# A change to a kernel

A Trainium2 kernel in Tile. Each change is traced through the code before it is run; then its result is given, and at the end why.

## The inputs

From the reference program:

~~~python
D_MODEL = 1024
BATCH = 1
SEQ = 256
DEPTH = 1
D_RNN = 1024
RNN_BLOCKS = 16
RNN_BW = D_RNN // RNN_BLOCKS
CONV_W = 4
LRU_C = 8.0
N_HEADS = 16
N_KV = 4
HEAD_DIM = 64
GROUP = N_HEADS // N_KV
WINDOW = 128
BLOCK_Q = 128
Q_DIM = N_HEADS * HEAD_DIM
KV_DIM = N_KV * HEAD_DIM
N_EXPERTS = 32
TOP_K = 4
D_FF = 1024
SWIGLU_LIMIT = 7.0
SWIGLU_ALPHA = 1.702
MOE_BLOCK = 128
EPS = 1e-6
SPLITS = (D_RNN, D_RNN, Q_DIM, KV_DIM, KV_DIM, D_MODEL, D_MODEL)
D_IN = sum(SPLITS)
kernel_name = "hybrid_rglru_swa_sink_moe_block"
_drawn_inputs = setup_inputs
def setup_inputs(seed: int = 0) -> dict:
    key = jax.random.key(seed)
    ks = jax.random.split(key, 24)
    f32 = jnp.float32
    L = DEPTH
    def nrm(k, shape, scale):
        return jax.random.normal(k, shape, f32) * scale
    def gain(k, shape):
        return 1.0 + 0.05 * jax.random.normal(k, shape, f32)
    u = jax.random.uniform(ks[12], (L, D_RNN), f32, 0.9, 0.999)
    sig = u ** (1.0 / LRU_C)
    rg_lambda = jnp.log(sig) - jnp.log1p(-sig)
    return {
        "x": nrm(ks[0], (BATCH, SEQ, D_MODEL), 1.0),
        "c": nrm(ks[1], (BATCH, D_MODEL), 1.0),
        "w_ada": nrm(ks[2], (L, D_MODEL, 6 * D_MODEL), 0.5 * D_MODEL ** -0.5),
        "b_ada": nrm(ks[3], (L, 6 * D_MODEL), 0.02),
        "norm_pre_mix": gain(ks[4], (L, D_MODEL)),
        "norm_post_mix": gain(ks[5], (L, D_MODEL)),
        "norm_pre_ffn": gain(ks[6], (L, D_MODEL)),
        "norm_post_ffn": gain(ks[7], (L, D_MODEL)),
        "w_in": nrm(ks[8], (L, D_MODEL, D_IN), D_MODEL ** -0.5),
        "b_in": nrm(ks[9], (L, D_IN), 0.02),
        "conv_w": nrm(ks[10], (L, CONV_W, D_RNN), CONV_W ** -0.5),
        "conv_b": nrm(ks[11], (L, D_RNN), 0.02),
        "rg_w_a": nrm(ks[13], (L, RNN_BLOCKS, RNN_BW, RNN_BW), RNN_BW ** -0.5),
        "rg_b_a": nrm(ks[14], (L, D_RNN), 0.02),
        "rg_w_x": nrm(ks[15], (L, RNN_BLOCKS, RNN_BW, RNN_BW), RNN_BW ** -0.5),
        "rg_b_x": nrm(ks[16], (L, D_RNN), 0.02),
        "rg_lambda": rg_lambda,
        "attn_sinks": nrm(ks[17], (L, N_HEADS), 0.5),
        "w_o_rnn": nrm(ks[18], (L, D_RNN, D_MODEL), D_RNN ** -0.5),
        "w_o_attn": nrm(ks[19], (L, Q_DIM, D_MODEL), Q_DIM ** -0.5),
        "w_out": nrm(ks[20], (L, D_MODEL, D_MODEL), D_MODEL ** -0.5),
        "router_w": nrm(ks[21], (L, D_MODEL, N_EXPERTS), D_MODEL ** -0.5),
        "router_b": nrm(ks[22], (L, N_EXPERTS), 0.01),
        "moe_w1": nrm(jax.random.fold_in(ks[23], 0), (L, N_EXPERTS, D_MODEL, 2 * D_FF), D_MODEL ** -0.5),
        "moe_b1": nrm(jax.random.fold_in(ks[23], 1), (L, N_EXPERTS, 2 * D_FF), 0.02),
        "moe_w2": nrm(jax.random.fold_in(ks[23], 2), (L, N_EXPERTS, D_FF, D_MODEL), D_FF ** -0.5),
        "moe_b2": nrm(jax.random.fold_in(ks[23], 3), (L, N_EXPERTS, D_MODEL), 0.02),
    }
def setup_inputs(seed=0):
    import zlib
    import numpy as np
    out = dict(_drawn_inputs(seed))
    spreads = {}
    factors = {'norm_post_ffn': 4.123,
     'rg_b_a': 8.0,
     'rg_b_x': 8.0,
     'attn_sinks': 4.331,
     'router_b': 3.359,
     'moe_b1': 8.0,
     'moe_b2': 8.0}
    for name, (base, spread) in spreads.items():
        noise = np.random.default_rng([zlib.crc32(name.encode()), seed]).standard_normal(out[name].shape)
        drawn = base * np.exp(spread * noise) if base else spread * noise
        out[name] = __import__('jax').numpy.asarray(drawn.astype(out[name].dtype))
    for name, factor in factors.items():
        out[name] = (out[name] * factor).astype(out[name].dtype)
    return out
~~~

## The kernel

This version passes the check below. Parts that the changes do not touch are left out, as marked.

~~~python
import math
from contextlib import ExitStack
import concourse.bass as bass
import concourse.tile as tile
from concourse import mybir
from concourse._compat import with_exitstack
F32 = mybir.dt.float32
F32R = mybir.dt.float32r
I32 = mybir.dt.int32
AF = mybir.ActivationFunctionType
OP = mybir.AluOpType
AX = mybir.AxisListType
ENG = mybir.EngineType
P = 128
D = 1024
S = 256
KC = D // P
# ... lines 18 to 31 stand in the diff
BIG = 3.0e38
VEC = {}
_o = 0
for _n, _w in (("b_ada", 48), ("n_pre_mix", 8), ("n_post_mix", 8), ("n_pre_ffn", 8), ("n_post_ffn", 8),
               ("b_xr", 8), ("b_gr", 8), ("b_q", 8), ("b_k", 2), ("b_ga_r", 8), ("b_ga_a", 8),
               ("cw0", 8), ("cw1", 8), ("cw2", 8), ("cw3", 8), ("cb", 8), ("rba", 8), ("rbx", 8), ("lam", 8)):
    VEC[_n] = (_o, _w)
    _o += _w
NVEC = _o
ROWS = {"v": (0, 256), "sink": (256, 16), "rb": (272, 32)}
NROW = 304
@with_exitstack
def tile_hybrid_block(ctx: ExitStack, tc: tile.TileContext, x_in, c, vecs, rows, w_ada, w_g1, w_qk, w_v, w_gate,
                      w_bd, w_or, w_oa, w_o, w_router, w1, b1, w2, b2, out):
    nc = tc.nc
    consts = ctx.enter_context(tc.tile_pool(name="consts", bufs=1))
    big = ctx.enter_context(tc.tile_pool(name="big", bufs=1))
    ring = ctx.enter_context(tc.tile_pool(name="ring", bufs=RING))
    sm = ctx.enter_context(tc.tile_pool(name="sm", bufs=2))
    psum = ctx.enter_context(tc.tile_pool(name="psum", bufs=1, space=bass.MemoryType.PSUM))
    before_experts = ExitStack()
    tmp = before_experts.enter_context(tc.tile_pool(name="tmp", bufs=5))
    ctx.enter_context(tc.manual_schedule())
    def wtile(src, shape, queue=nc.sync):
        t = ring.tile([P] + list(shape), F32, name="w", tag="w")
        queue.dma_start(out=t, in_=src)
        return t
    def rtile(shape, name):
        return ring.tile([P] + list(shape), F32, name=name, tag="w")
    def t2(shape=(512,), parts=P, name="t2"):
        return tmp.tile([parts] + list(shape), F32, name=name, tag="t2")
    def bank(tag, shape=(512,), parts=P):
        return psum.tile([parts] + list(shape), F32, name="bank_" + tag, tag=tag, bufs={"p": 3, "a": 5}[tag])
    x = big.tile([P, 2, D], F32, name="x", tag="x")
    cs = rtile((2, D), "cs")
    cb, sc_ = cs[:, 0], cs[:, 1]
    nc.sync.dma_start(out=cb, in_=bass.AP(tensor=c.tensor, offset=c.offset, ap=[[0, P], [1, D]]))
    for t in range(2):
        nc.sync.dma_start(out=x[:, t], in_=x_in[:, t])
    wada = [ring.tile([P, 2, D], F32, name="w", tag="w")]
    for n in range(2):
        nc.sync.dma_start(out=wada[0][:, n], in_=w_ada[0, :, n])
    vec = tmp.tile([P, NVEC], F32, name="vec", bufs=1)
    nc.scalar.dma_start(out=vec, in_=vecs)
    def v(name, j=None):
        o, w = VEC[name]
        return vec[:, o:o + w] if j is None else vec[:, o + j:o + j + 1]
    small = consts.tile([P, 8], F32, name="small")
# ... lines 80 to 83 left out
    b = bank("p")
    for _ in range(WARM):
        nc.tensor.matmul(b, zero[:, :P], zero, start=True, stop=True)
    diff = t2((P,), name="diff")
    nc.gpsimd.iota(diff, pattern=[[1, P]], base=0, channel_multiplier=-1, allow_small_or_imprecise_dtypes=True)
    ident = consts.tile([P, P], F32, name="ident")
    nc.vector.tensor_scalar(ident, diff, 0.0, None, op0=OP.is_equal)
    iota = consts.tile([P, S], F32, name="iota")
    nc.gpsimd.iota(iota, pattern=[[1, S]], base=0, channel_multiplier=0, allow_small_or_imprecise_dtypes=True)
    nd = t2((P + S,), name="nd")
    nd0, nd1 = nd[:, :P], nd[:, P:]
    nc.gpsimd.iota(nd0, pattern=[[1, P]], base=0, channel_multiplier=-1, allow_small_or_imprecise_dtypes=True)
    nc.gpsimd.affine_select(out=nd0, in_=nd0, pattern=[[-1, P]], compare_op=OP.is_ge, fill=NEG, base=0,
                            channel_multiplier=1)
    nc.gpsimd.iota(nd1, pattern=[[1, S]], base=-P, channel_multiplier=-1, allow_small_or_imprecise_dtypes=True)
    nc.gpsimd.affine_select(out=nd1, in_=nd1, pattern=[[-1, S]], compare_op=OP.is_ge, fill=NEG, base=P,
                            channel_multiplier=1)
    nc.gpsimd.affine_select(out=nd1, in_=nd1, pattern=[[1, S]], compare_op=OP.is_ge, fill=NEG, base=-1,
                            channel_multiplier=-1)
# ... lines 103 to 109 left out
    nc.vector.scalar_tensor_tensor(junk[:, 1], x[:, 1], 1.0, x[:, 1], op0=OP.mult, op1=OP.mult,
                                   accum_out=ssq[:, 1:2])
    def ada_dot(wt, n, j):
        nc.vector.scalar_tensor_tensor(wt[:, n], wt[:, n], 1.0, sc_, op0=OP.mult, op1=OP.mult,
                                       accum_out=ada[:, j:j + 1])
    rt = sm.tile([P, 2], F32, name="rs")
    nc.scalar.activation(rt, ssq, AF.Sqrt, bias=eps, scale=1.0 / D)
# ... lines 117 to 133 left out
    o_, _ = VEC["b_ada"]
# ... lines 135 to 139 left out
    def split(w, pool=True, mid=lambda: None):
        hi, lo = [ring.tile([P, 2 * D], F32R, name=n_, tag="w") for n_ in ("hi", "lo")]
# ... lines 142 to 177 left out
    for k in range(KC):
# ... lines 179 to 184 left out
        wt = rtile((2048,), "w")
# ... lines 186 to 194 left out
        if k < PLAIN:
            for f in range(16):
                nc.tensor.matmul(g1(f), wt[:, f * P:(f + 1) * P], hT[k], start=k == 0 and f % 2 == 0, stop=False,
                                 skip_group_check=True)
# ... lines 199 to 214 left out
    def mm_pair(w, z, mid, late=False):
        b = bank("p", (2, S))
        turns = [(n, i, k) for n in range(2) for i in range(3) for k in range(KC)]
        if late:
            turns.sort(key=lambda t: t[2])
        for j, (n, i, k) in enumerate(turns):
# ... lines 221 to 223 left out
            nc.tensor.matmul(b[:, n], w[n][m][:, k * P:(k + 1) * P], z[l][:, k],
                             start=k == 0 and i == 0 and (n == 0 or not late), stop=k == KC - 1 and i == 2,
                             skip_group_check=True)
# ... lines 227 to 245 left out
    def ev_gate(i, b):
        if i % 4 == 0:
            mgate[i // 4] = big.tile([P, KC, S], F32, name="mgate", tag="A" if i >= 4 else "sgr")
        for n in range(2):
            f = 2 * (i % 4) + n
            nc.scalar.activation(mgate[i // 4][:, f], b[:, n], AF.Tanh, scale=0.5,
                                 bias=v("b_ga_r" if i >= 4 else "b_ga_a", f))
# ... lines 253 to 274 left out
    def rnn_mm(u):
        xc = xcs[u]
        ba, bx = bank("a", (2, S)), bank("a", (2, S))
        for n in range(2):
            f = 2 * u + n
            for i, b in enumerate((ba, bx)):
                for h in range(2):
                    hs = slice(h * 64, (h + 1) * 64)
                    nc.tensor.matmul(b[hs, n], wbd[hs, i, f], xc[hs, n], start=True, stop=True)
        return ba, bx
    def rnn_gates(u, bb):
        _, r_, i_, a_ = unit(u)
# ... lines 287 to 299 left out
        nc.scalar.activation(z, z, AF.Sigmoid, scale=2.0 * math.sqrt(2.0 / math.pi))
# ... lines 301 to 334 left out
    def att_mm(pr, st):
        blk, gs = STEPS[st]
        n = P * (blk + 1)
        bb = [bank("a", (len(gs), n)) for _ in range(2)]
        for i, g in enumerate(gs):
            for half in range(2):
                hs = slice(half * 64, (half + 1) * 64)
# ... lines 342 to 368 left out
    def att_exp(pr, half):
        if half == 0:
            nc.scalar.activation(ess[pr], ess[pr], AF.Exp)
        for blk, gs in STEPS:
            t = att_tile(pr, half, blk, gs[0])
            for i, g in enumerate(gs):
                h = half * 4 + g
                nc.scalar.activation(t[:, i], t[:, i], AF.Exp, bias=nms[pr][:, blk, h:h + 1],
                                     accum_out=dens[pr][:, blk, h:h + 1])
# ... lines 378 to 399 left out
    def att_apply(pr, blk):
        o = bank("a", (4, P))
        for kb in range(blk + 1):
            for half in range(2):
                kv = pr * 2 + half
                nc.tensor.matmul(o[half * 64:(half + 1) * 64], vv[:, kb, kv * 64:(kv + 1) * 64], pTs[kb, half],
                                 start=kb == 0, stop=kb == blk)
        if not ya:
            ya.append(big.tile([P, KC, S], F32R, name="ya", tag="q"))
            ya.append(ring.tile([P, KC, S], F32R, name="ya", tag="w"))
        hi, lo = [t[:, pr * 4:pr * 4 + 4, blk * P:(blk + 1) * P] for t in ya]
        nc.scalar.activation(hi, o, AF.Copy)
        nc.vector.tensor_tensor(lo, o, hi, op=OP.subtract)
# ... lines 413 to 415 left out
    order = [(E // 2 + i) % E for i in range(E)]
    w_in_, whl, w1_first = {}, {}, []
    rest = [*range(8, 12), *range(16, 20), *range(12, 16), *range(20, 24)]
# ... lines 419 to 476 left out
    def merge_a(i, b):
        c_ = slice(2 * i, 2 * i + 2)
        nc.vector.scalar_tensor_tensor(mg[:, c_], mgate[0][:, c_], 1.0, b, op0=OP.add, op1=OP.mult)
    def merge_r(i, b):
        if not mgp:
            mgp.extend(big.tile([P, KC, S], F32R, name="mgp", tag=tag) for tag in ("sgr", "gr"))
        c_ = slice(2 * i, 2 * i + 2)
        t = t2((2, S))
        nc.vector.scalar_tensor_tensor(t, mgate[1][:, c_], 1.0, b, op0=OP.add, op1=OP.mult)
        nc.vector.tensor_tensor(mg[:, c_], mg[:, c_], t, op=OP.add)
        nc.scalar.activation(mgp[0][:, c_], mg[:, c_], AF.Copy)
        nc.vector.tensor_tensor(mgp[1][:, c_], mg[:, c_], mgp[0][:, c_], op=OP.subtract)
# ... lines 489 to 491 left out
    for i in range(22):
        if i == 14:
            mg = big.tile([P, KC, S], F32, name="mg", tag="h")
        mid, after = PLAN.get(i, ("", ""))
        step(i, evac[i], lambda: run(mid))
        if i == 0:
            for f in range(8):
                b_ = g1b[4 + f // 2][:, (f % 2) * S:(f % 2 + 1) * S]
                nc.vector.tensor_scalar(gr[:, f], b_, v("b_gr", f), None, op0=OP.add)
        run(after)
    nc.vector.tensor_tensor(ada[:, 16:48], ada[:, 16:48], vec[:, o_ + 16:o_ + 48], op=OP.add)
    gm, a2, gf, sh2 = ada[:, 16:24], ada[:, 32:40], ada[:, 40:48], ada[:, 24:32]
    nc.vector.tensor_tensor(gm, gm, v("n_post_mix"), op=OP.mult)
    nc.vector.scalar_tensor_tensor(a2, a2, 1.0, v("n_pre_ffn"), op0=OP.add, op1=OP.mult)
    nc.vector.tensor_tensor(gf, gf, v("n_post_ffn"), op=OP.mult)
    def spread(dst, col):
        for i in range(2):
            b = bank("p")
            for n in range(4):
                k = 4 * i + n
                nc.tensor.transpose(b[:, n * P:(n + 1) * P], col[:, k:k + 1].to_broadcast([P, P]), ident)
            nc.scalar.activation(dst(i), b, AF.Copy)
    rws = big.tile([P, 2, D], F32, name="rws", tag="h")
    b2s = [big.tile([E, 512], F32, name="b2s", tag=tag) for tag in ("k", "v")]
    for i in range(2):
        nc.scalar.dma_start(out=b2s[i], in_=b2[:, i * 512:(i + 1) * 512])
    b1t, b1r = [t2() for _ in range(2)], consts.tile([P, 2, 512], F32R, name="b1r")
    for h in range(2):
        for i in range(2):
            nc.scalar.dma_start(out=b1t[h][64 * i:64 * i + 64], in_=b1[64 * h:64 * h + 64])
    sel = consts.tile([P, 64], F32R, name="sel")
    nc.vector.tensor_tensor(sel, ident[:, 0:64], ident[:, 64:128], op=OP.add)
    sel2 = consts.tile([64, E], F32R, name="sel2")
    nc.vector.tensor_tensor(sel2, ident[:64, 0:E], ident[:64, E:2 * E], op=OP.add)
    slot = consts.tile([P, 2], F32, name="slot")
    nc.gpsimd.iota(slot[:, 0:1], pattern=[[0, 1]], base=0, channel_multiplier=1, allow_small_or_imprecise_dtypes=True)
    nc.vector.tensor_scalar(slot[:, 1:2], slot[:, 0:1], float(CAP), -float(CAP), op0=OP.is_ge, op1=OP.mult)
    nc.vector.tensor_tensor(slot[:, 0:1], slot[:, 0:1], slot[:, 1:2], op=OP.add)
    for h in range(2):
        nc.scalar.activation(b1r[:, h], b1t[h], AF.Copy)
        nc.vector.tensor_tensor(b1r[64:, h], b1t[h][64:], b1r[64:, h], op=OP.subtract)
    counts_ = t2((2, P), name="before")
    before, ones = counts_[:, 0], counts_[:, 1]
    nc.gpsimd.iota(before, pattern=[[1, P]], base=0, channel_multiplier=-1, allow_small_or_imprecise_dtypes=True)
    nc.vector.tensor_scalar(before, before, 0.0, None, op0=OP.is_gt)
    nc.vector.memset(ones, 1.0)
    ht = rtile((2, D), "ht")
    h2T = big.tile([P, 2, KC, P], F32, name="h2T", tag="A")
    lg = consts.tile([P, 2, E + 4], F32, name="lg")
    nc.gpsimd.memset(lg[:, :, E:], -BIG)
    top = consts.tile([P, 2, 8], F32, name="top")
    mk = consts.tile([P, 2, E + 4], F32, name="mk")
    gate = consts.tile([P, 2, E], F32, name="gate")
    gslot = consts.tile([P, 4], F32, name="gslot")
# ... lines 546 to 552 stand in the diff
    def w_out(t, ks):
        for h in range(2):
            for k in ks:
                w = whl[22 + k // 2][k % 2]
                mm3(mixb[t, h], [m_[:, k, t * P:(t + 1) * P] for m_ in mgp], [w_[:, halves(h)] for w_ in w], k == 0,
                    k == KC - 1)
    def square(src, t, i):
        j = t2()
        nc.scalar.activation(j, src, AF.Square, accum_out=sums[:, t, i:i + 1])
    def first_half(t, i, e=EPS):
        part = sm.tile([P, 1], F32, name="part")
        nc.vector.tensor_scalar(part, sums[:, t, i:i + 1], 1.0 / D, e, op0=OP.mult, op1=OP.add)
        return part
    def rstd2(t, i, part=None):
        part = first_half(t, i) if part is None else part
        r = sm.tile([P, 1], F32, name="rs2")
        nc.scalar.activation(r, sums[:, t, i + 1:i + 2], AF.Sqrt, bias=part, scale=1.0 / D)
        nc.vector.reciprocal(r, r)
        return r
    def residual(t, mid=lambda: None):
        m = [t2() for _ in range(2)]
        for h in range(2):
            square(mixb[t, h], t, h)
            nc.vector.tensor_tensor(m[h], mixb[t, h], rws[:, 0, halves(h)], op=OP.mult)
            if h == 0:
                part = first_half(t, 0, 4 * EPS)
        r = rstd2(t, 0, part)
        mid()
        for h in range(2):
            s = halves(h)
            nc.vector.scalar_tensor_tensor(x[:, t, s], m[h], r, x[:, t, s], op0=OP.mult, op1=OP.add)
            square(x[:, t, s], t, 2 + h)
        for h in range(2):
            s = halves(h)
# ... lines 587 to 590 left out
    def norm2(t, part, mid=lambda: None):
        mid()
        r = rstd2(t, 2, part)
        nc.vector.tensor_scalar(ht[:, t, halves(0)], ht[:, t, halves(0)], r, None, op0=OP.mult)
        nc.scalar.activation(ht[:, t, halves(1)], ht[:, t, halves(1)], AF.Copy, scale=r)
    def turn_h2(t):
        for h in range(2):
            b = bank("p", (4, P))
            for n in range(4):
                nc.tensor.transpose(b[:, n], ht[:, t, (4 * h + n) * P:(4 * h + n + 1) * P], ident)
            if h == 0:
                nc.vector.tensor_copy(h2T[:, t, 0:4], b)
            else:
                nc.scalar.activation(h2T[:, t, 4:8], b, AF.Copy)
    def shifts():
        b = bank("p", (E,))
        for k in range(KC):
            nc.tensor.matmul(b, sh2[:, k:k + 1].to_broadcast([P, P]), rw[:, k], start=k == 0, stop=k == KC - 1)
        nc.vector.tensor_tensor(row[:, 272:304], row[:, 272:304], b, op=OP.add)
    def logits(t):
        lb = bank("p", (E,))
# ... lines 612 to 614 left out
    def choose(t, lb):
        nc.vector.tensor_tensor(lg[:, t, :E], lb, row[:, 272:304], op=OP.add)
        nc.vector.max(out=top[:, t], in_=lg[:, t, :E])
        nc.vector.memset(top[:, t, 4:8], -BIG)
        nc.vector.match_replace(out=mk[:, t], in_to_replace=top[:, t], in_values=lg[:, t], imm_value=BIG)
        nc.vector.tensor_scalar(mask[:, t], mk[:, t, :E], 1.0e38, None, op0=OP.is_ge)
# ... lines 621 to 627 left out
    def weigh():
# ... lines 629 to 631 left out
        for t in range(2):
            nc.vector.scalar_tensor_tensor(gate[:, t], gate[:, t], 1.0, mask[:, t], op0=OP.mult, op1=OP.mult,
                                           accum_out=den_g[:, t:t + 1])
# ... lines 635 to 638 left out
    hts = []
    def split_tokens():
        hth = big.tile([P, 2, D], F32R, name="hth", tag="q")
        htl = ring.tile([P, 2, D], F32R, name="htl", tag="w")
        for t in range(2):
            nc.scalar.activation(hth[:, t], ht[:, t], AF.Copy)
            nc.gpsimd.tensor_tensor(htl[:, t], ht[:, t], hth[:, t], op=OP.subtract)
        hts.extend((hth, htl))
    def slots(b, t, out):
        nc.vector.tensor_tensor(out, iota[:, None, 0:CAP].to_broadcast([P, 4, CAP]),
                                pos[:, t, 4 * b:4 * b + 4, None].to_broadcast([P, 4, CAP]), op=OP.is_equal)
    def gather(b, i, ts=range(2), ps=None):
        if b not in xgs:
            pms = t3("pm", (2, 4, CAP), F32R)
            for t in range(2):
                slots(b, t, pms[:, t])
            xgs[b] = (big.tile([P, KC, 4, CAP], F32, name="xg", tag="A" if b % 2 else "gr"), pms)
        xg, pms = xgs[b]
        if ps is None:
            ps = bank("p", (2, 4 * CAP))
        for n in range(2):
            f = 2 * i + n
            parts = hts or [ht]
            for t in ts:
                for j, z in enumerate(parts):
                    nc.tensor.matmul(ps[:, n], z[:, t, f * P:(f + 1) * P], pms[:, t].rearrange("p a b -> p (a b)"),
                                     start=t == 0 and n == 0 if len(ts) == 1 else t == 0 and j == 0,
                                     stop=t == 1 and j == len(parts) - 1, skip_group_check=len(ts) == 1)
        if ts[-1] == 1:
            for n in range(2):
                f = 2 * i + n
                nc.scalar.activation(xg[:, f].rearrange("p e s -> p (e s)"), ps[:, n], AF.Identity, bias=sh2[:, f:f + 1])
        return ps
    for i in range(22, 26):
# ... lines 673 to 676 left out
        if i == 22:
            shifts()
            spread(lambda i: rws[:, 0, halves(i)], gm)
        if i == 23:
            spread(lambda i: rws[:, 1, halves(i)], a2)
            nc.scalar.activation(warm, eps, AF.Sqrt)
    def keep_warm(n):
        for _ in range(n):
            nc.tensor.matmul(warm_b, ident, rws[:, 0, halves(0)], start=True, stop=True)
    b0 = order[0] // 4
    pm0 = t2((2, 4, CAP))
    w_out(0, range(4, 8))
    part = residual(0)
    norm2(0, part)
    w_out(1, range(4, 8))
    part = residual(1, lambda: turn_h2(0))
    warm_b = bank("a")
    keep_warm(KW[0])
    lb = logits(0)
    keep_warm(KW[1])
    norm2(1, part, lambda: choose(0, lb))
    number(0)
    slots(b0, 0, pm0[:, 0])
    xgs[b0] = (None, pm0)
    turn_h2(1)
    keep_warm(KW[2])
    lb = logits(1)
    pss = [gather(b0, i, (0,), bank("a", (2, 4 * CAP))) for i in range(2)]
    choose(1, lb)
    number(1)
    pss += [gather(b0, i, (0,), bank("a", (2, 4 * CAP))) for i in range(2, 4)]
# ... lines 708 to 775 stand in the diff
    def turned(li):
        n = li.shape[-1] // P
        ps = bank("p", (n, P))
        for j in range(n):
            nc.tensor.transpose(ps[:, j], li[:, j * P:(j + 1) * P], ident)
# ... lines 781 to 834 stand in the diff
        for i, z in enumerate((pos, gate)):
            for t in range(2):
                z2 = t3("gl", (2, E))
                nc.vector.tensor_copy(z2, z[:, t, None, :].to_broadcast([P, 2, E]))
                nc.tensor.transpose(ps[:, i, t * P:(t + 1) * P], z2.rearrange("p a b -> p (a b)"), ident)
        gT = t3("pm", (S,))
        nc.vector.tensor_copy(gT[:E], ps[:E, 1])
        nc.scalar.activation(bt, ps, AF.Copy)
# ... lines 843 to 855 stand in the diff
    def bias2(gT):
        for t in range(2):
            for h in range(2):
# ... lines 859 to 870 stand in the diff
            if k < KC - len(spaces):
                ts.append(wtile(w1[e, k], (2 * D,)))
            else:
                t = big.tile([P, 2 * D], F32, name="w", tag=spaces[k - KC])
                nc.sync.dma_start(out=t, in_=w1[e, k])
                ts.append(t)
        return ts
    def w2_load(e):
        ts = [wtile(w2[e, k], (2, D)) for k in range(3 if e == order[-1] else 4)]
        if e == order[-1]:
            ts.append(rtile((2, D), "w"))
# ... lines 882 to 955 stand in the diff
        if n == E - 2:
            turn(act[e], aT_p)
        combine(G, ys, ts=(0,))
# ... lines 959 to 997 stand in the diff
    def combine_last(G, ys, stop):
        for i, t, h in ((0, 0, 0), (0, 0, 1), (0, 1, 0), (1, 0, 0), (1, 0, 1), (0, 1, 1), (1, 1, 0), (1, 1, 1)):
# ... lines 1000 to 1009 stand in the diff
    def out_gain(t, h):
        nc.vector.tensor_tensor(os[:, t, h], fb[t, h], gfr[:, h], op=OP.mult)
    def out_add(t, h, r, vector=True):
        o = os[:, t, h]
        if vector:
            nc.vector.scalar_tensor_tensor(o, o, r, x[:, t, halves(h)], op0=OP.mult, op1=OP.add)
        else:
            nc.scalar.activation(o, o, AF.Copy, scale=r)
            nc.gpsimd.tensor_tensor(o, o, x[:, t, halves(h)], op=OP.add)
        (nc.sync if vector else nc.scalar).dma_start(out=out[t * P:(t + 1) * P, halves(h)], in_=o)
    out_square(0, 0)
    out_gain(0, 1)
    out_square(0, 1)
    out_gain(0, 0)
    part = first_half(0, 0)
    out_square(1, 0)
    out_gain(1, 1)
    r0 = rstd2(0, 0, part)
    part = first_half(1, 0)
    out_square(1, 1)
    out_gain(1, 0)
    out_add(0, 0, r0)
    r1_ = rstd2(1, 0, part)
    out_add(0, 1, r0, False)
    out_add(1, 0, r1_)
    out_add(1, 1, r1_)
def kernel(**inputs):
# ... lines 1037 to 1048 left out
    cut = np.cumsum([0, D, D, D, 256, 256, D, D])
# ... lines 1050 to 1052 left out
    def pairs(w):
        n = w.shape[1] // 256
        return w.reshape(KC, P, n, 2, P).transpose(2, 1, 3, 0, 4)
    ada_order = [j for k in range(8) for j in (k, 8 + k)] + list(range(16, 48))
    w_ada = a["w_ada"].T.reshape(48, P, D)[ada_order].reshape(24, 2, P, D).transpose(0, 2, 1, 3)
    vecs = np.concatenate([cols(z) for z in (
        a["b_ada"], a["norm_pre_mix"], a["norm_post_mix"], a["norm_pre_ffn"], a["norm_post_ffn"],
        bi[0], bi[1], bi[2], bi[3], bi[5], bi[6], a["conv_w"][0], a["conv_w"][1], a["conv_w"][2], a["conv_w"][3],
        a["conv_b"], a["rg_b_a"], a["rg_b_x"], a["rg_lambda"])], axis=1)
    rows = np.concatenate([bi[4], a["attn_sinks"], a["router_b"]])[None]
    bd = np.stack([a[n].reshape(KC, 2, 64, 64).transpose(1, 2, 0, 3).reshape(P, KC, 64)
                   for n in ("rg_w_a", "rg_w_x")], axis=1).reshape(P, D)
    apart = lambda z: np.concatenate([z[..., 0::2], z[..., 1::2]], axis=-1)
    arrays = {
        "x": a["x"].reshape(2, P, D).transpose(1, 0, 2),
# ... lines 1068 to 1071 left out
        "w_g1": np.concatenate([wi[0], wi[1]], axis=1).reshape(KC, P, 2048),
        "w_qk": np.concatenate([pairs(wi[3]), pairs(wi[2])], axis=0),
        "w_v": wi[4].reshape(KC, P, S).transpose(1, 0, 2),
        "w_gate": np.concatenate([pairs(wi[6]), pairs(wi[5])], axis=0),
# ... lines 1076 to 1087 left out
    args = [nc.dram_tensor(k, z.shape, F32, kind="ExternalInput").ap() for k, z in arrays.items()]
    args.append(nc.dram_tensor("out_0_dram", (S, D), F32, kind="ExternalOutput").ap())
# ... lines 1090 to 1093 left out
~~~

## The check

Each version is built for the chip and then run in the instruction-level simulator with its race detector on. The run must end, and the outputs must be finite and agree with the reference within bounds. A version can fail by a data race, a semaphore race, a deadlock, NaN or inf, wrong values, a read of memory that it has not written, or a refusal by the build. The simulator fills memory that was never written with NaN and refuses most reads of bytes that still belong to an earlier tile. Tile gives a tile its slot at its first write; tiles of one tag take their slots in the order in which the code first writes them, while other ready work may be reordered; a deadlock over slots is found when the kernel is built.

## Change 1, to the kernel above

~~~diff
--- before.py
+++ after.py
@@ -18,14 +18,13 @@
 NH = 16
 E = 32
 CAP = 64
-ROUNDS = ((0, CAP), (64, 32), (96, 64), (160, 64), (224, 32))
+JOBS = 15
 EPS = 1e-6
 LIMIT = 7.0
 ALPHA = 1.702
 RING = 18
 WARM = 5
 KW = (2, 2, 1)
-AGAIN = 6
 NEG = -1.0e30
 PLAN = {0: ('', 'g0 s1'), 1: ('', 'h0 c1 s0 c0'), 2: ('A', 'g1 m1 A'), 3: ('R1 A M00 m0', 'h1 A R0 X00'), 4: ('d1 M01', 's3 X01'), 5: ('d0 M02', 'X02 E00 D0 A M10 A'), 6: ('', 'M11 N00 X10 M12'), 7: ('E01 s2 X11 N01', 'X12 T000 A'), 8: ('P00 T010', 'E10 c2 A T011'), 9: ('P01 m2', 'N10 c3 E11'), 10: ('', 'N11 D1 g3 q0 q1 S0 T100'), 11: ('P10 A T110', 'R2 T111 g2 m3'), 12: ('R3 P11', 'h2 A'), 13: ('S1', 'h3 d2 D2 d3 D3 A'), 14: ('', 'q2 S2 q3 y0 S3'), 15: ('A y2', ''), 16: ('y1', 'A'), 17: ('', 'A y3'), 19: ('', 'A A')}
 ISSUE = {-1: 'wwaww', 0: 'aw', 2: 'w', 5: 'a', 8: 'aw', 11: 'w', 14: 'aa', 19: 'aw', 21: 'w', 22: 'aw', 28: 'w', 29: 'w', 31: 'w', 33: 'a', 36: 'aa', 37: 'aw', 42: 'w', 43: 'wawwa', 49: 'w', 50: 'w', 52: 'awa', 54: 'w', 60: 'w', 64: 'e', 69: 'ww', 71: 'e', 72: 'e', 74: 'e', 76: 'eee'}
@@ -546,7 +545,6 @@
     mask = consts.tile([P, 2, E], F32, name="mask")
     pos = consts.tile([P, 2, E], F32, name="pos")
     sums = consts.tile([P, 2, 4], F32, name="sums")
-    cnt = consts.tile([1, E], I32, name="cnt")
     mixb = {(t, h): bank("a") for t in range(2) for h in range(2)}
     def halves(h):
         return slice(h * 512, (h + 1) * 512)
@@ -708,68 +706,66 @@
     slots(b0, 1, pm0[:, 1])
     xgs[b0] = (big.tile([P, KC, 4, CAP], F32, name="xg", tag="A" if b0 % 2 else "gr"), pm0)
     gather(b0, 0, (1,), pss[0])
-    nb = bank("p", (E,), 1)
+    nb = bank("p", (E,))
     for t in range(2):
-        nc.tensor.matmul(nb, ones[:, 0:1], mask[:, t], start=t == 0, stop=t == 1)
+        nc.tensor.matmul(nb, ones, mask[:, t], start=t == 0, stop=t == 1)
+    cnt = consts.tile([P, E], F32, name="cnt")
     nc.vector.tensor_copy(cnt, nb)
-    at_end = sorted(order[:AGAIN] + order[-2:])
-    assert at_end == list(range(at_end[0], at_end[0] + AGAIN + 2))
-    most = consts.tile([1, 1], I32, name="most")
-    nc.vector.tensor_reduce(most, cnt[:, at_end[0]:at_end[-1] + 1], axis=AX.X, op=OP.max)
+    jobs = consts.tile([P, 16], F32, name="jobs")
+    job_e, job_4e, job_s = [consts.tile([P, 16], F32, name=n_) for n_ in ("job_e", "job_4e", "job_s")]
+    job_i = consts.tile([1, 2, 16], I32, name="job_i")
+    def list_jobs():
+        v, n = t3("gl", (3, E)), 3 * E
+        flat = v.rearrange("p a b -> p (a b)")
+        rank = t3("ys", (n,))
+        nc.vector.tensor_scalar(rank, iota[:, :n], -1.0, float(n), op0=OP.mult, op1=OP.add)
+        for r in range(3):
+            nc.vector.tensor_scalar(v[:, r], cnt, float(CAP * (r + 1)), None, op0=OP.is_gt)
+        nc.vector.tensor_tensor(flat, flat, rank, op=OP.mult)
+        nc.vector.max(out=jobs[:, 0:8], in_=flat)
+        nc.vector.match_replace(out=rank, in_to_replace=jobs[:, 0:8], in_values=flat, imm_value=0.0)
+        nc.vector.max(out=jobs[:, 8:16], in_=rank)
+        nc.vector.tensor_scalar(job_e, jobs, -1.0, float(n), op0=OP.mult, op1=OP.add)
+        nc.vector.tensor_scalar(job_s, job_e, float(E), None, op0=OP.is_ge)
+        nc.vector.tensor_scalar(job_4e, job_e, float(2 * E), None, op0=OP.is_ge)
+        nc.vector.tensor_tensor(job_s, job_s, job_4e, op=OP.add)
+        nc.vector.scalar_tensor_tensor(job_e, job_s, -float(E), job_e, op0=OP.mult, op1=OP.add)
+        nc.vector.tensor_scalar(job_e, job_e, float(E - 1), None, op0=OP.min)
+        nc.vector.tensor_scalar(job_s, job_s, 1.0, float(CAP), op0=OP.add, op1=OP.mult)
+        nc.vector.tensor_scalar(job_4e, job_e, 4.0, None, op0=OP.mult)
+        nc.vector.tensor_copy(job_i[:, 0], jobs[0:1])
+        nc.vector.tensor_copy(job_i[:, 1], job_e[0:1])
     before_experts.close()
     tmp2 = ctx.enter_context(tc.tile_pool(name="tmp2", bufs=1))
     def t3(tag, shape=(512,), dtype=F32):
         return tmp2.tile([P] + list(shape), dtype, name=tag, tag=tag, bufs=1)
-    def shape(r):
-        s0, w = ROUNDS[r]
-        return s0, w, P // w, D // (P // w)
-    def gather1(e, r):
-        s0, w = ROUNDS[r]
-        pms = t3("gl", (2, w), F32R)
-        for t in range(2):
-            nc.vector.tensor_scalar(pms[:, t], iota[:, s0:s0 + w], pos[:, t, e:e + 1], None, op0=OP.is_equal)
-        ps = bank("p", (KC, w))
-        turns = [(f, t, z) for f in range(KC) for t in range(2) for z in hts]
-        for i, (f, t, z) in enumerate(turns):
-            nc.tensor.matmul(ps[:, f], z[:, t, f * P:(f + 1) * P], pms[:, t], start=i == 0, stop=i == len(turns) - 1,
-                             skip_group_check=True)
-        xg = t3("aT", (KC, w))
-        nc.vector.tensor_tensor(xg, ps, sh2[:, :, None].to_broadcast([P, KC, w]), op=OP.add)
-        return xg
     picks = {}
     def pick(e):
         picks[e] = tmp2.tile([P, 2, 2, CAP], F32R, name="pick", tag="pick", bufs=2)
         nc.gpsimd.tensor_copy(picks[e].rearrange("p a b s -> p (a b) s"),
                               sel[:, 4 * e % 64:4 * e % 64 + 4, None].to_broadcast([P, 4, CAP]))
-    def first(e, xk, w1t, ks=range(KC), bb=None, r=0):
-        _, w, q_, n_ = shape(r)
+    def first(xk, w1t, bias, ks=range(KC), bb=None):
         bb = bb or (bank("a"), bank("a"))
-        if r == 0 and e not in picks:
-            pick(e)
         for k in ks:
             if k == KC - 1:
                 for i, o in enumerate(bb):
-                    c0, rows_ = (4 * e + 2 * i) % 64, b1r[:, e // 16]
-                    if r == 0:
-                        nc.tensor.matmul(o, picks[e][:, i].rearrange("p a b -> p (a b)"), rows_, start=False, stop=False)
-                        continue
-                    for q in range(q_):
-                        nc.tensor.matmul(o[q * w:(q + 1) * w, :n_],
-                                         sel[:, c0 + q * n_ // 512:c0 + q * n_ // 512 + 1].bitcast(F32).to_broadcast([P, w]),
-                                         rows_[:, q * n_ % 512:q * n_ % 512 + n_].bitcast(F32), start=False, stop=False)
+                    hs = bias(i)
+                    for j, (m, z) in enumerate(hs):
+                        nc.tensor.matmul(o, m.rearrange("p a b -> p (a b)"), z, start=False, stop=False)
             for i, o in enumerate(bb):
-                for q in range(q_):
-                    c0 = i * D + q * n_
-                    nc.tensor.matmul(o[q * w:(q + 1) * w, :n_], xk(k), w1t[k][:, c0:c0 + n_], start=k == 0,
+                for q in range(2):
+                    c0 = i * D + q * 512
+                    nc.tensor.matmul(o[q * CAP:(q + 1) * CAP], xk(k), w1t[k][:, c0:c0 + 512], start=k == 0,
                                      stop=k == KC - 1)
         return bb
-    def swiglu(bb, r=0):
-        n_ = shape(r)[3]
-        g, l = [b[:, :n_] for b in bb]
-        gl, s, li = t3("gl", (n_,)), t3("ys", (n_,)), t3("aT" if r else "li", (n_,))
-        nc.vector.tensor_scalar(gl, g, LIMIT, None, op0=OP.min)
+    def bias1(e):
+        pick(e)
+        return lambda i: [(picks[e][:, i], b1r[:, e // 16])]
+    def swiglu(bb):
+        gl, s, li = t3("gl"), t3("ys"), t3("li")
+        nc.vector.tensor_scalar(gl, bb[0], LIMIT, None, op0=OP.min)
         nc.scalar.activation(s, gl, AF.Sigmoid, scale=ALPHA)
-        nc.vector.tensor_scalar(li, l, LIMIT, -LIMIT, op0=OP.min, op1=OP.max)
+        nc.vector.tensor_scalar(li, bb[1], LIMIT, -LIMIT, op0=OP.min, op1=OP.max)
         nc.vector.scalar_tensor_tensor(li, li, 1.0, gl, op0=OP.add, op1=OP.mult)
         nc.vector.tensor_tensor(li, li, s, op=OP.mult)
         return li
@@ -781,54 +777,28 @@
         return ps
     def turn(li, aT):
         nc.scalar.activation(aT, turned(li), AF.Copy)
-    def marks(e, r):
-        s0, w, q_, _ = shape(r)
-        pg = t3("gl", (2, q_, w))
-        for t in range(2):
-            nc.vector.tensor_scalar(pg[:, t], iota[:, None, s0:s0 + w].to_broadcast([P, q_, w]), pos[:, t, e:e + 1], None,
-                                    op0=OP.is_equal)
-        return pg
-    def spots(e, pg, i=1, G=None):
-        ps = bank("p", (S + 1,))
-        for t in range(2):
-            nc.tensor.transpose(ps[:, t * P:(t + 1) * P], pg[:, t].rearrange("p a b -> p (a b)"), ident)
-        for t in range(2):
-            nc.tensor.matmul(ps[:, S:], pg[:, t].rearrange("p a b -> p (a b)"), gate[:, t, e:e + 1], start=t == 0,
-                             stop=t == 1)
-        if G is None:
-            G = tmp2.tile([P, S], F32R, name="G", tag="G1", bufs=1)
-        g = gslot[:, i:i + 1]
-        nc.scalar.activation(G, ps[:, :S], AF.Copy)
-        nc.scalar.activation(g, ps[:, S:], AF.Copy)
-        return G, g
-    def second(aT, w2t, G, ks=range(KC), y=None, r=0, raw=False):
-        _, w, q_, n_ = shape(r)
+    def second(aT, w2t, ks=range(KC), y=None):
         y = y or bank("a")
-        j_ = n_ // P
         for k in ks:
-            lhs = aT[:, k % j_, k // j_ * w:(k // j_ + 1) * w]
-            for q in range(q_):
-                nc.tensor.matmul(y[q * w:(q + 1) * w, :n_], lhs, w2t[k // 2][:, k % 2, q * n_:(q + 1) * n_],
-                                 start=k == 0, stop=k == KC - 1)
-        return y if ks[-1] < KC - 1 or raw else second_out(y, G, r)
-    def second_out(y, G, r=0):
-        n_ = shape(r)[3]
-        hi, lo = [tmp2.tile([P, n_], F32R, name="ys", tag=tag, bufs=1) for tag in ("ys", "gl")]
-        nc.scalar.activation(hi, y[:, :n_], AF.Copy, scale=G[1])
-        nc.vector.scalar_tensor_tensor(lo, y[:, :n_], G[1], hi, op0=OP.mult, op1=OP.subtract)
+            for q in range(2):
+                nc.tensor.matmul(y[q * CAP:(q + 1) * CAP], aT[:, k % 4, k // 4 * CAP:(k // 4 + 1) * CAP],
+                                 w2t[k // 2][:, k % 2, q * 512:(q + 1) * 512], start=k == 0, stop=k == KC - 1)
+        return y
+    def gated(y, G):
+        hi, lo = [tmp2.tile([P, 512], F32R, name="ys", tag=tag, bufs=1) for tag in ("ys", "gl")]
+        nc.scalar.activation(hi, y, AF.Copy, scale=G[1])
+        nc.vector.scalar_tensor_tensor(lo, y, G[1], hi, op0=OP.mult, op1=OP.subtract)
         return hi, lo
-    def combine(G, ys, r=0, ts=range(2)):
-        _, w, q_, n_ = shape(r)
+    def combine(G, ys, ts=range(2)):
         for t in ts:
-            for q0 in range(0, q_, 2):
-                b = {q: bank("p", (n_,)) for q in (q0, q0 + 1)}
-                for i in (1, 0):
-                    for q in b:
-                        qs = slice(q * w, (q + 1) * w)
-                        nc.tensor.matmul(b[q], G[0][qs, t * P:(t + 1) * P], ys[i][qs], start=i == 1, stop=i == 0)
-                for q in b:
-                    d = ff[:, t, q * n_:(q + 1) * n_]
-                    nc.vector.tensor_tensor(d, d, b[q], op=OP.add)
+            b = [bank("p") for _ in range(2)]
+            for i in (1, 0):
+                for q in range(2):
+                    qs = slice(q * CAP, (q + 1) * CAP)
+                    nc.tensor.matmul(b[q], G[0][qs, t * P:(t + 1) * P], ys[i][qs], start=i == 1, stop=i == 0)
+            for q in range(2):
+                d = ff[:, t, halves(q)]
+                nc.vector.tensor_tensor(d, d, b[q], op=OP.add)
     bt = consts.tile([64, 2, S], F32R, name="bt")
     def rows_turned():
         ps = bank("p", (2, S), 64)
@@ -843,13 +813,16 @@
         nc.vector.tensor_tensor(bt[E:, 1], ps[E:, 1], bt[E:, 1], op=OP.subtract)
         nc.vector.tensor_scalar(bt[E:, 0], ps[E:, 0], 0.0, None, op0=OP.mult)
         return gT
-    def spots0(e, i=0, G=None):
+    def spots0(row_of, i=0, G=None, first_slot=None):
         ps = bank("p", (2, S))
-        nc.tensor.matmul(ps, sel2[:, e:e + 1].to_broadcast([64, P]), bt, start=True, stop=True)
+        nc.tensor.matmul(ps, row_of.to_broadcast([64, P]), bt, start=True, stop=True)
         if G is None:
             G = tmp2.tile([P, S], F32R, name="G", tag="G", bufs=1)
         g = gslot[:, i:i + 1]
-        nc.vector.tensor_scalar(G, ps[:, 0], slot[:, 0:1], None, op0=OP.is_equal)
+        if first_slot is None:
+            nc.vector.tensor_scalar(G, ps[:, 0], slot[:, 0:1], None, op0=OP.is_equal)
+        else:
+            nc.vector.tensor_scalar(G, ps[:, 0], first_slot, slot[:, 0:1], op0=OP.subtract, op1=OP.is_equal)
         nc.vector.scalar_tensor_tensor(t3("pg", (S,)), G, 1.0, ps[:, 1], op0=OP.mult, op1=OP.mult,
                                        accum_out=g)
         return G, g
@@ -859,12 +832,6 @@
                 b = bank("p")
                 nc.tensor.matmul(b, gT[:E, t * P:(t + 1) * P], b2s[h], start=True, stop=True)
                 nc.scalar.activation(ff[:, t, halves(h)], b, AF.Copy)
-    engines = [ENG.PE, ENG.Activation, ENG.DVE]
-    def more(n, r, body):
-        with tc.If(n > ROUNDS[r][0]):
-            body(r)
-            if r + 1 < len(ROUNDS):
-                more(n, r + 1, body)
     def w1_load(e, spaces=()):
         ts = w1_first if e == order[0] else []
         for k in range(len(ts), KC):
@@ -882,74 +849,51 @@
             for i in range(2):
                 nc.sync.dma_start(out=ts[3][:, i], in_=w2[e, 3, :, i])
         return ts
-    def first_more(e, r, w1t):
-        if r == 1 and not shared:
-            spare[:] = [bank("a"), bank("a")]
-        x1 = gather1(e, r)
-        first(e, lambda k: x1[:, k], w1t, bb=spare, r=r)
-        turn(swiglu(spare, r), held[e % 2, r])
-    def second_more(e, r, w2t):
-        G = spots(e, marks(e, r), 1)
-        combine(G, second(held[e % 2, r], w2t, G, y=shared[0] if shared else None, r=r), r)
-    held, act, num, w1ts, w2ts, spare, shared = {}, {}, {}, {}, {}, [], []
+    act, w1ts, w2ts = {}, {}, {}
     e = order[0]
     w1ts[e] = w1_load(e)
     bb = None
     xk = lambda e: lambda k: xgs[e // 4][0][:, k, e % 4]
     gather(b0, 1, (1,), pss[1])
-    bb = first(e, xk(e), w1ts[e], range(0, 2))
+    b1_ = bias1(e)
+    bb = first(xk(e), w1ts[e], b1_, range(0, 2))
     gather(b0, 2, (1,), pss[2])
-    bb = first(e, xk(e), w1ts[e], range(2, 4), bb)
+    bb = first(xk(e), w1ts[e], b1_, range(2, 4), bb)
     gather(b0, 3, (1,), pss[3])
-    bb = first(e, xk(e), w1ts[e], range(4, 8), bb)
+    bb = first(xk(e), w1ts[e], b1_, range(4, 8), bb)
     weigh()
     act[e] = swiglu(bb)
-    def note(e):
-        num[e] = nc.values_load(cnt[:, e:e + 1], engines=engines, min_val=0, max_val=S,
-                                skip_runtime_bounds_check_because="a count of the tokens")
     rest = lambda: None
     for n in range(1, E - 1):
         p_, e = order[n - 1], order[n]
         if n == 1:
             gT = rows_turned()
             split_tokens()
+            list_jobs()
         w1ts[e] = w1_load(e, ("sgr", "h", "A") if n == 1 else ())
+        b1_ = bias1(e)
+        bb = first(xk(e), w1ts[e], b1_, range(0, 1))
+        rest()
         if n == E - 2:
-            bb = first(e, xk(e), w1ts[e], range(0, 1))
-            rest()
-            bb = first(e, xk(e), w1ts[e], range(1, 4), bb)
+            bb = first(xk(e), w1ts[e], b1_, range(1, 4), bb)
             tail = rtile((2048,), "tail")
             gfr = tail[:, :D].rearrange("p (a b) -> p a b", a=2)
             spread(lambda i: gfr[:, i], gf)
             Gt = tmp2.tile([P, 2, S], F32R, name="G", tag="pm", bufs=1)
-            Gs = [spots0(f, 2 + i, Gt[:, i]) for i, f in enumerate(order[-2:])]
+            Gs = [spots0(sel2[:, f:f + 1], 2 + i, Gt[:, i]) for i, f in enumerate(order[-2:])]
             aT_p = tail[:, D:D + 512].rearrange("p (a b) -> p a b", a=4)
-            bb = first(e, xk(e), w1ts[e], range(4, 8), bb)
+            bb = first(xk(e), w1ts[e], b1_, range(4, 8), bb)
         else:
-            bb = first(e, xk(e), w1ts[e], range(0, 1))
-            rest()
-            bb = first(e, xk(e), w1ts[e], range(1, 8), bb)
-        if n >= AGAIN:
-            note(e)
-            more(num[e], 1, lambda r: first_more(e, r, w1ts[e]))
+            bb = first(xk(e), w1ts[e], b1_, range(1, 8), bb)
         w2ts[p_] = w2_load(p_)
         aT = t3("aT", (4, P))
         turn(act[p_], aT)
-        G = spots0(p_)
+        G = spots0(sel2[:, p_:p_ + 1])
         act[e] = swiglu(bb)
         if n == 1:
             ff = big.tile([P, 2, D], F32, name="ff", tag="h")
             bias2(gT)
-            halls = [big.tile([P, 4, P], F32, name="held", tag=tag) for tag in "kv"]
-            hall = big.tile([P, 4, 4, P], F32, name="held", tag="sgr")
-            halls += [hall[:, i] for i in range(4)]
-            for i in range(2):
-                held.update({(i, 2): halls[i], (i, 3): halls[2 + i], (i, 1): halls[4 + i][:, 0:2],
-                             (i, 4): halls[4 + i][:, 2:4]})
-        y = second(aT, w2ts[p_], G, raw=True)
-        if n > AGAIN:
-            more(num[p_], 1, lambda r: second_more(p_, r, w2ts[p_]))
-        ys = second_out(y, G)
+        ys = gated(second(aT, w2ts[p_]), G)
         if n < E - 4:
             for i in (0, 1) if n == 1 else (n % 4,):
                 gather(order[n - n % 4 + 4] // 4, i)
@@ -959,39 +903,70 @@
         rest = lambda G=G, ys=ys: combine(G, ys, ts=(1,))
     p_, e = order[-2:]
     w1ts[e], w2ts[p_], w2ts[e] = w1_load(e), w2_load(p_), w2_load(e)
-    bb = first(e, xk(e), w1ts[e], range(0, 1))
+    b1_ = bias1(e)
+    bb = first(xk(e), w1ts[e], b1_, range(0, 1))
     rest()
-    bb = first(e, xk(e), w1ts[e], range(1, 8), bb)
-    every = engines + [ENG.SP]
-    some = nc.values_load(most, engines=every, min_val=0, max_val=S,
-                          skip_runtime_bounds_check_because="a count of the tokens")
-    with tc.If(some > CAP):
-        spare[:] = [bank("a"), bank("a")]
-        shared.append(bank("a"))
-        note(e)
-        more(num[e], 1, lambda r: first_more(e, r, w1ts[e]))
-        more(num[p_], 1, lambda r: second_more(p_, r, w2ts[p_]))
-        more(num[e], 1, lambda r: second_more(e, r, w2ts[e]))
-        flat = w1ts[e]
-        wt = [w.rearrange("p (a b) -> p a b", a=2) for w in flat[:4]]
-        for f in order[:AGAIN]:
-            again = nc.values_load(cnt[:, f:f + 1], engines=every, min_val=0, max_val=S,
-                                   skip_runtime_bounds_check_because="a count of the tokens")
-            with tc.If(again > CAP):
-                for k in range(KC):
-                    nc.scalar.dma_start(out=flat[k], in_=w1[f, k])
-                first_more(f, 1, flat)
-                more(again, 2, lambda r: first_more(f, r, flat))
-                for k in range(4):
-                    nc.scalar.dma_start(out=wt[k], in_=w2[f, k])
-                second_more(f, 1, wt)
-                more(again, 2, lambda r: second_more(f, r, wt))
+    bb = first(xk(e), w1ts[e], b1_, range(1, 8), bb)
+    working = [ENG.PE, ENG.Activation, ENG.DVE, ENG.Pool]
+    job_w = [rtile((2 * D,), "w") for _ in range(KC)]
+    for_bias = consts.tile([P, 8], F32, name="for_bias")
+    nc.gpsimd.iota(for_bias, pattern=[[CAP, 2], [-1, 4]], base=0, channel_multiplier=1,
+                   allow_small_or_imprecise_dtypes=True)
+    high = consts.tile([P, 2], F32, name="high")
+    nc.gpsimd.iota(high[:, 0:1], pattern=[[0, 1]], base=0, channel_multiplier=1, allow_small_or_imprecise_dtypes=True)
+    nc.vector.tensor_scalar(high[:, 1:2], high[:, 0:1], float(CAP), -float(CAP), op0=OP.is_ge, op1=OP.mult)
+    nc.vector.tensor_scalar(for_bias, for_bias, high[:, 1:2], None, op0=OP.add)
+    nc.vector.tensor_scalar(high[:, 1:2], high[:, 0:1], float(E), -float(E), op0=OP.is_ge, op1=OP.mult)
+    nc.vector.tensor_tensor(high[:, 0:1], high[:, 0:1], high[:, 1:2], op=OP.add)
+    def job(j):
+        e = nc.values_load(job_i[:, 1, j:j + 1], engines=[ENG.Pool], min_val=0, max_val=E - 1,
+                           skip_runtime_bounds_check_because="limited to the last expert")
+        w1t, w2t = job_w, [t_.rearrange("p (a f) -> p a f", a=2) for t_ in job_w[:4]]
+        for k in range(KC):
+            nc.gpsimd.dma_start(out=w1t[k], in_=w1[bass.ds(e, 1), k].rearrange("o p f -> (o p) f"))
+        eq, at = t3("pg", (E,)), sm.tile([P, 2], F32, name="at")
+        nc.vector.tensor_scalar(eq, iota[:, :E], job_e[:, j:j + 1], None, op0=OP.is_equal)
+        for t in range(2):
+            nc.vector.scalar_tensor_tensor(t3("li", (E,)), eq, 1.0, pos[:, t], op0=OP.mult, op1=OP.mult,
+                                           accum_out=at[:, t:t + 1])
+        nc.vector.tensor_scalar(at, at, job_s[:, j:j + 1], None, op0=OP.subtract)
+        pms = t3("gl", (2, CAP), F32R)
+        for t in range(2):
+            nc.vector.tensor_scalar(pms[:, t], iota[:, :CAP], at[:, t:t + 1], None, op0=OP.is_equal)
+        ps = bank("p", (KC, CAP))
+        turns = [(f, t, z) for f in range(KC) for t in range(2) for z in hts]
+        for i, (f, t, z) in enumerate(turns):
+            nc.tensor.matmul(ps[:, f], z[:, t, f * P:(f + 1) * P], pms[:, t], start=i == 0, stop=i == len(turns) - 1,
+                             skip_group_check=True)
+        xg = t3("aT", (KC, CAP))
+        nc.vector.tensor_tensor(xg, ps, sh2[:, :, None].to_broadcast([P, KC, CAP]), op=OP.add)
+        row_of = sm.tile([64, 1], F32R, name="row_of")
+        nc.vector.tensor_scalar(row_of, high[:64, 0:1], job_e[:64, j:j + 1], None, op0=OP.is_equal)
+        picked = t3("gl", (8, CAP), F32R)
+        nc.vector.tensor_scalar(picked, for_bias[:, :, None].to_broadcast([P, 8, CAP]), job_4e[:, j:j + 1], None,
+                                op0=OP.is_equal)
+        bias = lambda i: [(picked[:, 4 * h + 2 * i:4 * h + 2 * i + 2], b1r[:, h]) for h in range(2)]
+        bb = first(lambda k: xg[:, k], w1t, bias)
+        for k in range(4):
+            nc.gpsimd.dma_start(out=w2t[k], in_=w2[bass.ds(e, 1), k].rearrange("o p a f -> (o p) a f"))
+        aT = t3("aT", (4, P))
+        turn(swiglu(bb), aT)
+        G = spots0(row_of, first_slot=job_s[:, j:j + 1])
+        combine(G, gated(second(aT, w2t), G))
+    def left(j):
+        return nc.values_load(job_i[:, 0, j:j + 1], engines=working, min_val=0, max_val=3 * E,
+                              skip_runtime_bounds_check_because="the rank of a pair")
+    with tc.If(left(0) > 0):
+        job(0)
+        for j in range(1, JOBS):
+            with tc.If(left(j) > 0):
+                job(j)
     act[e] = swiglu(bb)
     nc.scalar.activation(warm, eps, AF.Sqrt)
-    y = second(aT_p, w2ts[p_], Gs[0], range(0, 2), bank("p"))
+    y = second(aT_p, w2ts[p_], range(0, 2), bank("p"))
     aT_e = t3("aT", (4, P))
     turn(act[e], aT_e)
-    y = second(aT_p, w2ts[p_], Gs[0], range(2, 4), y)
+    y = second(aT_p, w2ts[p_], range(2, 4), y)
     fb = {(t, h): bank("a") for t in range(2) for h in range(2)}
     for (t, h), b in fb.items():
         nc.tensor.matmul(b, ident, ff[:, t, halves(h)], start=True, stop=False, skip_group_check=True)
@@ -1000,10 +975,10 @@
             qs = slice(h * CAP, (h + 1) * CAP)
             nc.tensor.matmul(fb[t, h], G[0][qs, t * P:(t + 1) * P], ys[i][qs], start=False, stop=stop and i == 1,
                              skip_group_check=True)
-    ys = second(aT_p, w2ts[p_], Gs[0], range(4, 8), y)
-    y = second(aT_e, w2ts[e], Gs[1], range(0, 2), bank("p"))
+    ys = gated(second(aT_p, w2ts[p_], range(4, 8), y), Gs[0])
+    y = second(aT_e, w2ts[e], range(0, 2), bank("p"))
     combine_last(Gs[0], ys, False)
-    combine_last(Gs[1], second(aT_e, w2ts[e], Gs[1], range(2, 8), y), True)
+    combine_last(Gs[1], gated(second(aT_e, w2ts[e], range(2, 8), y), Gs[1]), True)
     os, junk = [rtile((2, 2, 512), n_) for n_ in ("os", "junk")]
     def out_square(t, h):
         nc.scalar.activation(junk[:, t, h], fb[t, h], AF.Square, accum_out=sums[:, t, h:h + 1])
~~~

### Trace

1. The diff, hunk by hunk.
- Constants: `ROUNDS` and `AGAIN` go; `JOBS = 15` comes.
- The I32 `cnt` goes. `nb` becomes [128, 32] in a "p" bank, and `cnt` becomes F32 [128, 32]. New consts are `jobs`, `job_e`, `job_4e`, `job_s` and `job_i`; `list_jobs` uses tags "gl" and "ys".
- `first`, `swiglu`, `second`, `gated` and `combine` are fixed to width 64; `bias1` calls `pick`.
- `spots0` takes `row_of` and `first_slot`. `more`, `held`, `spare` and `shared` go.
- The tail adds eight ring tiles `job_w`, plus `for_bias`, `high`, `job` and nested `tc.If`. `job` takes "p" and "a" banks, tmp2 tags, "sm" tiles and SWDGE loads at a register offset.

2. Counts. `matmul(nb, ones, mask[:, t])` has fp32 `ones` [128, 128] and gives the count on every partition. It stands before `before_experts.close()`, so `ones` is still alive. `cnt` is fully written by `tensor_copy(cnt, nb)`.

3. `list_jobs` by numbers. n = 96 and `rank` = 96 − i. The three `is_gt` lines write all of `v`. Pair (r, e) is live when cnt > 64(r+1). The counts sum to 256·4 = 1024, and each live pair needs more than 64 tokens, so at most 15 pairs exist, which matches `JOBS`. For i = 37: `job_s` = 1+0 → (1+1)·64 = 128 and `job_e` = 37−32 = 5. For an empty entry: i = 96, `job_s` = 2, `job_e` = 32, clamped to 31. `t3` is defined by the time of the call at n == 1. The arithmetic holds.

4. Bias selection. `for_bias[p, 4h+s]` = p + 64h − s, less 64 for p ≥ 64. Equality with 4e gives p mod 64 = 4e + s − 64h. For e = 20, h = 0 needs 80+s, which never matches, and h = 1 needs 16+s, equal to `4*e % 64`. Both `bias(i)` matmuls use `start=False` after k = 0 has opened the group. `row_of` matches p mod 32 == e, as a column of `sel2` does. These values are consistent with the main path.

5. Tags in tmp2 within `job`, each with one slot. In "gl", `pms` is read by the gather before `picked` is written, and `picked` is read by `first` before swiglu's `gl` is written. In "aT", `xg` is consumed before `aT`. Does "li" collide with a live activation? `act[p_]` was written at n == E−2 and is consumed there by `turn(act[e], aT_p)`. `act[e]` is made after the `If`. The slot is therefore free. "G" is released by `rest()` before the block, and `Gs` lives under "pm".

6. PSUM slots at the `If`. Tag "a" has 5 slots. The last expert's `bb` holds 2 across the block, because `act[e] = swiglu(bb)` comes after it. The `bb` inside `job` is a local name and takes 2 more; `second` takes 1. That is 5 at most, and each job's banks end inside its own body. Tag "p" has 3 slots: `ps`, the turn and `spots0` come in sequence, then 2 in `combine`. This fits, provided the slots of one inner `If` are returned before the next; the old code hoisted `spare` and `shared` out of the inner blocks, so that point stays a risk.

7. Ring slots at the `If`, with `RING = 18` on tag "w". The tiles that hold its slots as the block is reached are these:
- `htl` from `split_tokens`, read in `job` through `hts`: 1.
- `tail`, holding `gfr` and `aT_p`, read after the block: 1.
- `w2ts[p_]`, 4 tiles, first read by `second(aT_p, w2ts[p_], range(0, 2), ...)` after the block: 4.
- `w2ts[e]`, 3 + 1 tiles, read at the end: 4.
- `w1ts[e]`, 8 tiles, last read by `first(xk(e), w1ts[e], b1_, range(1, 8), bb)` before the block.

The sum is 18, which equals `RING`, and it explains why the old code reloaded into `flat = w1ts[e]`. Do eight more tiles fit? A slot is given at the first write. The first writes of `job_w` are the `dma_start(out=w1t[k], ...)` lines in `job(0)`, after the last read of `w1ts[e]`, and nothing in the new block reads `w1ts[e]`. Its 8 slots can be released before the block, so 10 + 8 = 18 fits with none spare. All `w2ts` loads are written earlier in code order and hold their slots already. `os` and `junk` come after the release of `job_w`. No cycle appears in the count.

8. `job_w` is declared outside the `If` and is written and read only inside it. When the branch is skipped the tiles are never written, and nobody reads them. The Trainium skill does not say whether the builder accepts a slot that is first taken inside a conditional by a tile declared outside it.

9. Engines in the block. `working` lists PE, ACT, DVE and Pool, and every instruction in `job` lies on one of them; SP has no work there. `e` is loaded on Pool only, and only `nc.gpsimd.dma_start` uses it. The Trainium skill, "DMA: Bandwidth & Descriptors", states that GpSimd issues software-generated DMAs on the same 16 engines, and that a dependent DMA needs the completion semaphore rather than queue order. The w2 loads overwrite `job_w[:4]` through a view of the same tiles after `first` has read them, so the write-after-read edge is on tracked tiles. Shapes: `w1[ds(e,1), k]` gives [128, 2048], and `w2` gives [128, 2, 1024], both F32 to F32. The index lies in 0..31.

10. Operand legality. `spots0` feeds `row_of` [64, 1] F32R, broadcast to [64, 128], against F32R `bt`, the same form as `sel2[:, f:f+1]`. `G` uses two pointer scalars, `job_s[:, j]` and `slot[:, 0:1]`. The Trainium skill, "VectorE: DVE Perf Modes", requires them to share a dtype, and both are F32. `G` reads one PSUM tensor input. `job_i[:, 0]` is a cast of exact small integers from partition 0. `picked` is [8, 64] F32R, 2 KiB, no more than "gl" held. The new consts add under 600 bytes per partition while `held` and tag "G1" (1 KiB) go.

11. Values of a job. `at` = pos − 64(r+1), and `pms` picks slots 0..63; unselected tokens rely on `pos` from `number`, whose lines are left out. The gather sets `start=i == 0` alone over disjoint columns of one bank. The Trainium skill, "PSUM — Partial Sum Buffer", names this idiom: later groups find their bits clear and overwrite. `G` compares pos − `first_slot` with p mod 64, the same slots as `pms`. `combine` adds to `ff` before `fb` reads it.

12. The main loop. `bias1(e)` now calls `pick(e)` before `first`, with 2 slots on "pick"; each pick is read at k == 7 of its own expert and is freed before expert n+2. The removed waits belonged to `more`, whose tiles are all gone. `spots0(..., i=0)` in `job` rewrites `gslot[:, 0]`, while `Gs` uses columns 2 and 3.

13. Weighing. No fault follows from the printed lines. The riskiest new access is the first write of `job_w` inside `job(0)`: it needs all 8 slots of `w1ts[e]`, and the line `bb = first(xk(e), w1ts[e], b1_, range(1, 8), bb)` frees them before the block, bringing the ring to exactly 18. What remains possible is a slot deadlock or a refusal over tiles taken inside conditionals (steps 6 and 8), then a refusal of the register-offset DMA. The forecast is a pass.

Verdict before the run: it passes the check (chance of passing: 57 in 100).

### Result

The version deadlocked.

~~~text
DeadlockException: Deadlock detected!
Tile bank_a_7170 (needed by I-7108, BassTileConditionalBlock from kernel.py::959) is waiting for a slot of tag 'a' of pool 'psum' (bufs=5); only 2 of that tag's slots are held (by bank_a_7042, bank_a_7043), but this control-flow block can't start until as many are free as its body uses.
If the tiles on a line above must be live at the same time, raise bufs= for their tag or give some of them another tag.
  line 1065, in kernel: with tile.TileContext(nc) as tc:
~~~

## Trying a fix

Block I-7108, at `kernel.py::959`, is `with tc.If(left(0) > 0)`. Tag "a" has 5 slots; 2 are held, most likely by the last expert's `bb`, whose `swiglu` follows the block. Three are free, so the body's demand must exceed three. Each `job` creates two banks in `first` and one in `second`; 15 nested jobs create 45. Step 6 took three as the peak and named the missing hoist only as a risk; the message shows that the inner jobs' banks add to the demand. The lines `bb = first(lambda k: xg[:, k], w1t, bias)` and `second(aT, w2t)` set it off. A repair can create three banks once for all jobs. Moving `swiglu(bb)` ahead instead would occupy "li", which each job needs.

~~~diff
--- before.py
+++ after.py
@@ -947,5 +947,5 @@
                                 op0=OP.is_equal)
         bias = lambda i: [(picked[:, 4 * h + 2 * i:4 * h + 2 * i + 2], b1r[:, h]) for h in range(2)]
-        bb = first(lambda k: xg[:, k], w1t, bias)
+        bb = first(lambda k: xg[:, k], w1t, bias, bb=spare[:2])
         for k in range(4):
             nc.gpsimd.dma_start(out=w2t[k], in_=w2[bass.ds(e, 1), k].rearrange("o p a f -> (o p) a f"))
@@ -953,9 +953,10 @@
         turn(swiglu(bb), aT)
         G = spots0(row_of, first_slot=job_s[:, j:j + 1])
-        combine(G, gated(second(aT, w2t), G))
+        combine(G, gated(second(aT, w2t, y=spare[2]), G))
     def left(j):
         return nc.values_load(job_i[:, 0, j:j + 1], engines=working, min_val=0, max_val=3 * E,
                               skip_runtime_bounds_check_because="the rank of a pair")
     with tc.If(left(0) > 0):
+        spare = [bank("a") for _ in range(3)]
         job(0)
         for j in range(1, JOBS):
~~~

The outer block now creates three "a" banks and the inner blocks none: with the two held, that is exactly five. Reuse between jobs is ordered by the tracked reads of `swiglu` and `gated` before the next job's matmuls. The ring stays at 10 + 8 = 18, and "p" is free at the block. A hidden fault may still show: the ring with no spare slot, or registers over 15 nested conditions. A pass is likelier than not. Chance of passing: 66 in 100.

The patched version passed the check.

The run confirms that three shared "a" banks end the deadlock. The words "15 nested conditions" above are wrong: `job(0)` stands in the outer block itself, and the other 14 jobs stand in sibling `tc.If` blocks inside it. The 45 banks stand. The patched version was not run on a chip. The patch cures the fault for the check and keeps the job list. It gives up separate bank tiles per job, so the matmuls of `first` in a job wait for the previous job's `swiglu` to read the same two banks.

## Why change 1 failed

The deciding rule comes from the message: a block waits until its whole body's slots are free. `job(0)` alone makes three "a" banks and three slots were free, so a demand above three includes banks of the inner jobs. Whether the 14 sibling blocks add to one another is not printed. The kernel before the change also held the last expert's banks across its `If`, but `spare[:] = [bank("a"), bank("a")]` and `shared.append(bank("a"))` gave every nested block the same three tiles. The repair on a chip: not run.

On a chip. The build stops while the instructions are being ordered, so no program exists and nothing reaches a chip.

The trace in hindsight. Step 6 reached the place and used the wrong count: "That is 5 at most, and each job's banks end inside its own body." As a count of lifetimes, five is a safe bound: within a job the last read of `bb` comes before the first write of `y`, so the peak is 2 + 2. The step assumed that a block takes slots as its tiles become live. It noticed that `spare` and `shared` had been hoisted, but it did not ask why the last block of the passing kernel makes exactly three "a" tiles. Counting the `bank("a")` calls under the outer `If` against the free slots would have shown the departure.

The pass that step 13 forecast rests on that count. Step 13 ranked the first write of `job_w` as the riskiest access. The patched version keeps `job_w` unchanged and passes, so the doubts of steps 8 and 13 about `job_w` and its loads are not faults in that check.

To carry over. When a change makes pool tiles inside a `tc.If` while tiles of the same tag that the body does not use stay live across it, count every tile of that tag that the body makes or first writes, nested blocks included, against the free slots; the peak of lifetimes is not the test here. The count alone does not stop the build when no tile of the tag is held across the block: in the patched version each job still makes seven "p" tiles on three slots. A removed hoist of shared tiles is a sign that this count has grown.
